# A change to a kernel

A Trainium2 kernel in raw Bass for eight cores. Each change is traced through the code before it is run; then its result is given, and at the end why.

## The inputs

From the reference program:

~~~python
D_MODEL = 1024
BATCH = 8
SEQ = 2048
DEPTH = 1
GRID_W = 64
CTX_LEN = 256
LRU_WIDTH = 1024
LRU_HEADS = 8
LRU_HEAD_DIM = LRU_WIDTH // LRU_HEADS
LRU_C = 8.0
CONV_WIDTH = 4
CONV_PAD_LEFT = 2
CONV_PAD_RIGHT = CONV_WIDTH - 1 - CONV_PAD_LEFT
FOURIER_WIDTH = 512
FOURIER_GROUPS = 4
FOURIER_GROUP_DIM = FOURIER_WIDTH // FOURIER_GROUPS
N_BRANCHES = 2
IN_COLS = 2 * LRU_WIDTH + FOURIER_WIDTH + N_BRANCHES * D_MODEL
D_FF = 4 * D_MODEL
N_MOD = 6
EPS = 1e-6
POS_MAX_PERIOD = 10000.0
def setup_inputs(seed: int = 0) -> dict:
    key = jax.random.key(seed)
    ks = jax.random.split(key, 24)
    f32 = jnp.float32
    nrm = lambda k, shape, fan_in: jax.random.normal(k, shape, f32) * (fan_in ** -0.5)
    u = jax.random.uniform(ks[12], (DEPTH, 2, LRU_WIDTH), f32, minval=0.9, maxval=0.999)
    s = u ** (1.0 / LRU_C)
    lam = jnp.log(s) - jnp.log1p(-s)
    return {
        "x": jax.random.normal(ks[0], (BATCH, SEQ, D_MODEL), f32),
        "c": jax.random.normal(ks[1], (BATCH, D_MODEL), f32),
        "ctx": jax.random.normal(ks[2], (BATCH, CTX_LEN, D_MODEL), f32),
        "c_ctx": jax.random.normal(ks[3], (D_MODEL,), f32),
        "w_mod": nrm(ks[4], (DEPTH, D_MODEL, N_MOD * D_MODEL), D_MODEL),
        "b_mod": 0.01 * jax.random.normal(ks[5], (DEPTH, N_MOD * D_MODEL), f32),
        "g_mix": 1.0 + 0.05 * jax.random.normal(ks[6], (DEPTH, D_MODEL), f32),
        "w_in": nrm(ks[7], (DEPTH, D_MODEL, IN_COLS), D_MODEL),
        "conv_w": nrm(ks[8], (DEPTH, CONV_WIDTH, LRU_WIDTH), CONV_WIDTH),
        "conv_b": 0.01 * jax.random.normal(ks[9], (DEPTH, LRU_WIDTH), f32),
        "w_a": nrm(ks[10], (DEPTH, 2, LRU_HEADS, LRU_HEAD_DIM, LRU_HEAD_DIM), LRU_HEAD_DIM),
        "b_a": 0.01 * jax.random.normal(ks[11], (DEPTH, 2, LRU_WIDTH), f32),
        "w_x": nrm(ks[13], (DEPTH, 2, LRU_HEADS, LRU_HEAD_DIM, LRU_HEAD_DIM), LRU_HEAD_DIM),
        "b_x": 0.01 * jax.random.normal(ks[14], (DEPTH, 2, LRU_WIDTH), f32),
        "lam": lam,
        "w_lru_out": nrm(ks[15], (DEPTH, LRU_WIDTH, D_MODEL), LRU_WIDTH),
        "w_f_out": nrm(ks[16], (DEPTH, FOURIER_WIDTH, D_MODEL), FOURIER_WIDTH),
        "w_out": nrm(ks[17], (DEPTH, D_MODEL, D_MODEL), D_MODEL),
        "g_mlp": 1.0 + 0.05 * jax.random.normal(ks[18], (DEPTH, D_MODEL), f32),
        "w1": nrm(ks[19], (DEPTH, D_MODEL, D_FF), D_MODEL),
        "w2": nrm(ks[20], (DEPTH, D_FF, D_MODEL), D_FF),
        "g_final": 1.0 + 0.05 * jax.random.normal(ks[21], (D_MODEL,), f32),
    }
~~~

## The kernel

This version passes the check below. Parts that the changes do not touch are left out, as marked.

~~~python
import math
import numpy as np
import ml_dtypes
from contextlib import ExitStack
import concourse.bass as bass
import concourse.mybir as mybir
from concourse.bass_utils import run_bass_kernel_spmd
F32 = mybir.dt.float32
BF16 = mybir.dt.bfloat16
AF = mybir.ActivationFunctionType
ALU = mybir.AluOpType
T = 2048
D = 1024
CT = 256
TL = CT + T
# ... lines 16 to 18 left out
GMOD1, GMOD1C, GMOD2, HGT1 = 0, 8, 16, 24
HBA, HBX, HCS, NQ, QQ, EPSC = 32, 48, 64, 80, 81, 82
V_C, V_CC, V_BM, V_GMIX, V_GMLP, V_CW, V_CB, V_BA, V_BX, V_LAM, V_GF = 0, 8, 16, 64, 72, 80, 112, 120, 136, 152, 168
XOFF = [0] + [CT + b * 512 for b in range(4)]
BLEN = [CT, 512, 512, 512, 512]
DOFF = [XOFF, [T] + [b * 512 for b in range(4)]]
BO = (2, 3, 0, 1)
MODN = (1, 3, 3, 3, 2, 2, 2, 0)
UG2 = ((0,), (1,), (2,), (3,), (4,), (5, 6), (7,), ())
FO_C = ((), (0,), (1,), (2,), (3,), (4,), (6,), ())
# ... lines 29 to 34 stand in the diff
    def din(name, shape, dt=F32):
        return nc.dram_tensor(name, shape, dt, kind="ExternalInput").ap()
    x_d = din("x", [4, 128, 8, 512])
    ctx_d = din("ctx", [128, 8, CT])
    pos_d = din("pos", [128, 384])
# ... lines 40 to 49 left out
    w1_d = din("w1", [8, 128, 4, 8, 128])
# ... lines 51 to 58 left out
    x1_d = nc.dram_tensor("x1_scr", [4, 128, 8, 512], F32, kind="Internal").ap()
    banks = [nc.alloc_psum_tensor("bank%d" % i, [128, 512], F32) for i in range(8)]
# ... lines 61 to 64 left out
    def at(name, shape, dt, off):
        n = 2 if dt == BF16 else 4
        for s in shape[1:]:
            n *= s
        assert off % 32 == 0 and off + n <= limit, "%s ends %d over" % (name, off + n - limit)
        return nc.alloc_sbuf_tensor_at(name, shape, dt, offset=off)
# ... lines 71 to 78 left out
    hv = keep("hv", [128, 96], F32)
    ones = keep("ones", [128, 128], F32)
    siluc = keep("siluc", [128, 16], BF16)
    modL = keep("modL", [128, 48], F32)
# ... lines 83 to 86 left out
    hT = keep("hT", [128, 4, 8, 512], BF16)
    R1 = cursor[0]
    R2 = R1 + 64 * KB + 128
    yt = at("yt", [128, 4, 16, 512], BF16, R1)
    xb = [at("xb0", [128, 8, 512], F32, R2 + 40 * KB), at("xb1", [128, 8, 512], F32, R2 + 56 * KB),
          at("xb2", [128, 8, 512], F32, R1), at("xb3", [128, 8, 512], F32, R1 + 16 * KB)]
    xcb = at("xcb", [128, 8, CT], F32, R2 + 72 * KB)
    wma = [at("wma%d" % b, [128, 8, 512], BF16, R1 + (32 + 8 * b) * KB) for b in range(4)]
    pos = at("pos", [128, 384], F32, R2 + 88 * KB)
    rs = [at("rs%d" % i, [128, 512], F32, R2 + (90 + 2 * i) * KB) for i in range(2)]
# ... lines 97 to 99 left out
    Z = at("Z", [128, 8, 4, 256], BF16, R1 + 32 * KB)
# ... lines 101 to 124 left out
    thr, aa = [], []
# ... lines 126 to 129 left out
    mult = [at("mult%d" % d, [128, TL], BF16, o + d * 2 * TL) for d in range(2)]
    o += 4 * TL
    thi = [at("thi%d" % d, [128, TL], BF16, o + d * 2 * TL) for d in range(2)]
# ... lines 133 to 144 left out
    umid = at("umid", [128, 4], BF16, o + 2112)
    wg1 = at("wg1_s", [128, 8, 8, 128], BF16, R2)
# ... lines 147 to 153 stand in the diff
    sq2 = [at("sq2%d" % i, [128, 512], F32, o + (2 + 2 * i) * KB) for i in range(2)]
    acc2 = at("acc2", [128, 512], F32, o + 6 * KB)
    rs2 = at("rs2", [128, 512], F32, o + 8 * KB)
    xn2 = [at("xn2%d" % i, [128, 512], F32, o + (10 + 2 * i) * KB) for i in range(2)]
    pos2 = at("pos2", [128, 384], F32, o + 14 * KB)
    w1 = at("w1_s", [128, 32, 8, 128], BF16, R1)
    hid = at("hid", [128, 32, 512], BF16, R2)
    w2 = at("w2_s", [128, 8, 32, 128], BF16, R2 + 32 * KB)
    x2a = [at("x2a%d" % b, [128, 4, 512], F32, off_h + b * 8 * KB) for b in range(4)]
    x2b = at("x2b", [128, 4, 512], F32, R2 + 96 * KB)
    sq3 = at("sq3", [128, 512], F32, off_hc)
    acc3 = at("acc3", [128, 512], F32, off_hc + 2048)
    es = ExitStack()
    def sem(name):
        return es.enter_context(nc.semaphore(name))
    d_vec, d_pos, d_id, d_four = sem("d_vec"), sem("d_pos"), sem("d_id"), sem("d_four")
    d_x = [sem("d_x%d" % i) for i in range(5)]
    d_wma = [sem("d_wma%d" % i) for i in range(4)]
    d_wf = [sem("d_wf%d" % i) for i in range(4)]
    d_tab = [sem("d_tab%d" % i) for i in range(2)]
    d_wx, d_wy, d_wgt, d_wg2, d_wfo, d_wmb = sem("d_wx"), sem("d_wy"), sem("d_wgt"), sem("d_wg2"), sem("d_wfo"), sem("d_wmb")
    d_wg1 = [sem("d_wg1%d" % i) for i in range(4)]
    d_wlru = [sem("d_wlru%d" % i) for i in range(4)]
    d_wout = [sem("d_wout%d" % i) for i in range(2)]
    d_w1 = [sem("d_w1%d" % i) for i in range(8)]
    d_w2 = [sem("d_w2%d" % i) for i in range(8)]
    d_xp = [sem("d_xp%d" % i) for i in range(2)]
    d_x1s = [sem("d_x1s%d" % i) for i in range(2)]
    d_x1r = [sem("d_x1r%d" % i) for i in range(2)]
    d_out = [sem("d_out%d" % i) for i in range(4)]
# ... lines 184 to 191 stand in the diff
    pe_p, pe_q, pe_ny, a_p, a_ny, v_yf = sem("pe_p"), sem("pe_q"), sem("pe_ny"), sem("a_p"), sem("a_ny"), sem("v_yf")
    pe_f, v_f, a_dg = sem("pe_f"), sem("v_f"), sem("a_dg")
    pe_g, a_g, a_exp, p_sq, a_mult = sem("pe_g"), sem("a_g"), sem("a_exp"), sem("p_sq"), sem("a_mult")
    v_t1, v_bt, v_h, v_hs, p_yl = sem("v_t1"), sem("v_bt"), sem("v_h"), sem("v_hs"), sem("p_yl")
    pe_g2, a_g2, pe_fo, v_t2 = sem("pe_g2"), sem("a_g2"), sem("pe_fo"), sem("v_t2")
    pe_uy, a_uy, pe_mm, v_mm = sem("pe_uy"), sem("a_uy"), sem("pe_mm"), sem("v_mm")
# ... lines 198 to 207 stand in the diff
        ring.append((s, n))
    mods = 0
# ... lines 210 to 233 left out
    def yv(h):
        return yt[:, :, h, :]
    def sp_prog(e):
        e.dma_start(out=vecs[:], in_=vecs_d).then_inc(d_vec, 16)
        e.dma_start(out=pos[:], in_=pos_d).then_inc(d_pos, 16)
        e.dma_start(out=xb[0][:], in_=x_d[2]).then_inc(d_x[0], 16)
        e.dma_start(out=xb[1][:], in_=x_d[3]).then_inc(d_x[1], 16)
        e.wait_ge(d_wma[2], 16)
        e.dma_start(out=xb[2][:], in_=x_d[0]).then_inc(d_x[2], 16)
        e.dma_start(out=xb[3][:], in_=x_d[1]).then_inc(d_x[3], 16)
        e.dma_start(out=xcb[:], in_=ctx_d).then_inc(d_x[4], 16)
# ... lines 245 to 247 left out
        e.dma_start(out=odd[:], in_=odd_d).then_inc(d_four, 16)
        e.wait_ge(a_h, 24)
# ... lines 250 to 267 stand in the diff
                    e.wait_ge(d_x1s[i], 64)
                e.wait_ge(a_h2, 32)
            else:
                for i in range(4):
                    e.wait_ge(v_fin, 8 * (b - 1) + 2 * (i + 1))
                    xx = x2a[b - 1] if i < 2 else x2b
                    j = 2 * (i % 2)
                    e.dma_start(out=out_d[b - 1][:, 2 * i:2 * i + 2, :], in_=xx[:, j:j + 2, :]).then_inc(d_out[i], 16)
# ... lines 276 to 278 left out
            e.dma_start(out=x2a[b][:], in_=x1_d[b][:, 0:4, :]).then_inc(d_x1r[0], 16)
            e.dma_start(out=x2b[:], in_=x1_d[b][:, 4:8, :]).then_inc(d_x1r[1], 16)
        for i in range(4):
            e.wait_ge(v_fin, 24 + 2 * (i + 1))
            xx = x2a[3] if i < 2 else x2b
# ... lines 284 to 287 left out
    def pe_prog(e):
        def norm_sum(n):
            w = CT if n == 4 else 512
            if n >= 2:
                e.wait_ge(a_rt, n - 1)
            for i in range(2):
                e.wait_ge(v_red, 2 * n + i + 1)
                ins = e.matmul(banks[6 + n % 2][:, 0:w], lhsT=ones[:], rhs=red[i][:, 0:w], start=i == 0, stop=i == 1)
                ins.then_inc(pe_sum, 1)
        def in_four(n):
            for g in range(4):
# ... lines 299 to 306 left out
                for k in range(8):
                    if g == 0:
                        e.wait_ge(a_h, 8 * n + k + 1)
                    ins = e.matmul(banks[i % 4][:], lhsT=wf[g][:, k, :], rhs=hT[:, BO[n], k, :], start=k == 0, stop=k == 7)
# ... lines 311 to 351 left out
        def seq_dft(n):
# ... lines 353 to 370 left out
            if kb == 1:
                e.wait_ge(a_p, n + 1)
                for i in range(8):
                    ins = e.matmul(banks[6][:, 0:1], lhsT=Z[:, i, g, 0:128], rhs=alt[:, 0:1], start=i == 0, stop=i == 7)
# ... lines 375 to 393 left out
        def gate2(dc):
            e.wait_ge(d_wg2, 16 * (dc + 1))
            for b in range(4):
                bank = bank_for("g2", 4 * dc + b)
                for k in range(8):
                    ins = e.matmul(bank[:], lhsT=wg2[:, k, :], rhs=hT[:, b, k, :], start=k == 0, stop=k == 7)
                ins.then_inc(pe_g2, 1)
        def four_out(dc, b):
# ... lines 402 to 404 left out
            for k in range(4):
                ins = e.matmul(bank[:], lhsT=wfo[:, k, :], rhs=yfT[:, k, b * 512:(b + 1) * 512], start=k == 0, stop=k == 3)
            ins.then_inc(pe_fo, 1)
        def in_y(h):
            e.wait_ge(d_wy, 16 * (h + 1))
            for b in range(4):
                bank = bank_for("uy", 4 * h + b)
                for k in range(8):
                    ins = e.matmul(bank[:], lhsT=wy[:, k, :], rhs=hT[:, b, k, :], start=k == 0, stop=k == 7)
                ins.then_inc(pe_uy, 1)
        def mod_rest(i):
            e.wait_ge(d_wmb, 16 * (i + 1))
            bank = bank_for("mod", i)
            for c in range(2):
                for k in range(8):
                    ins = e.matmul(bank[:, c:c + 1], lhsT=wmb[:, c, k, :], rhs=siluc[:, k:k + 1], start=k == 0, stop=k == 7)
            ins.then_inc(pe_mm, 1)
# ... lines 422 to 427 stand in the diff
                    e.wait_ge(a_g1, i - 1)
                elif i == 0:
                    e.wait_ge(v_f, 80)
                for k in range(8):
                    ins = e.matmul(banks[4 + i % 2][:], lhsT=wg1[:, dc, k, :], rhs=hT[:, b, k, :], start=k == 0, stop=k == 7)
                ins.then_inc(pe_g1, 1)
# ... lines 434 to 439 stand in the diff
                if b == 0 and dc % 2 == 0:
                    e.wait_ge(d_wlru[dc // 2], 16)
                if i >= 2:
                    e.wait_ge(v_tm, i - 1)
                for k in range(8):
                    ins = e.matmul(banks[i % 2][:], lhsT=wlru[:, dc, k, :], rhs=yt[:, b, k, :], start=k == 0, stop=k == 7)
                ins.then_inc(pe_l, 1)
        def out_proj(b):
            for j in range(8):
# ... lines 449 to 453 left out
                for k in range(8):
                    if j == 0:
                        e.wait_ge(v_mg, 8 * b + k + 1)
                    ins = e.matmul(banks[2 + i % 2][:], lhsT=wout[:, j, k, :], rhs=mg[:, k, :], start=k == 0, stop=k == 7)
                ins.then_inc(pe_o, 1)
        def sum2(b):
            if b == 0:
                e.wait_ge(a_uy, 32)
                e.wait_ge(v_mm, 16)
            if b >= 2:
                e.wait_ge(a_rt2, b - 1)
            e.wait_ge(v_acc2, 7 * (b + 1))
# ... lines 466 to 473 stand in the diff
                e.wait_ge(v_tm, 32)
                e.wait_ge(a_g1, 32)
# ... lines 476 to 482 stand in the diff
            if b == 0:
                e.wait_ge(d_w2[j], 16)
            if i >= 3:
                e.wait_ge(v_2, i - 2)
            elif i == 0:
                e.wait_ge(v_x1, 32)
# ... lines 489 to 495 stand in the diff
            if b == 0:
                e.wait_ge(a_rt2, 4)
            else:
                e.wait_ge(a_rt3, b)
            e.wait_ge(v_acc3, 7 * (b + 1))
            e.matmul(banks[7][:], lhsT=ones[:], rhs=acc3[:], start=True, stop=True).then_inc(pe_s3, 1)
        e.wait_ge(v_ones, 1)
        norm_sum(0)
        norm_sum(1)
        e.wait_ge(a_pre, 1)
        for b in range(4):
            e.wait_ge(d_wma[b], 16)
            for j in range(4):
                for k in range(8):
                    ins = e.matmul(banks[b][:, 2 * j:2 * j + 2], lhsT=wma[b][:, k, j * 128:(j + 1) * 128],
                                   rhs=siluc[:, k:16:8], start=k == 0, stop=k == 7)
# ... lines 512 to 524 stand in the diff
        e.wait_ge(d_four, 48)
        e.wait_ge(a_rt, 5)
# ... lines 527 to 536 left out
        for q in range(4):
            ins = e.matmul(banks[7][0:1, q * 128:(q + 1) * 128], lhsT=umid[:, q:q + 1], rhs=fcm[:, 0:128], start=True,
# ... lines 539 to 576 left out
        gate1(0)
        gate1(1)
# ... lines 579 to 593 stand in the diff
                up(b, f)
                if f == 3:
                    if b == 0:
                        sum2(3)
# ... lines 598 to 602 left out
    def act_prog(e):
        def squares(n):
            src = xcb if n == 4 else xb[n]
            w = CT if n == 4 else 512
            for i in range(2):
# ... lines 608 to 614 stand in the diff
        def root(n):
            w = CT if n == 4 else 512
# ... lines 617 to 624 stand in the diff
            for k in range(8):
                if k % 4 == 0:
                    e.wait_ge(v_xn, 2 * n + k // 4 + 1)
                if n == 4:
                    e.activation(out=hcT[:, k, :], in_=xcb[:, k, :], func=AF.Identity,
                                 scale=hv[:, GMOD1C + k:GMOD1C + k + 1], bias=modC[:, k:k + 1]).then_inc(a_h, 1)
                else:
                    e.activation(out=hT[:, BO[n], k, :], in_=xb[n][:, k, :], func=AF.Identity,
                                 scale=hv[:, GMOD1 + k:GMOD1 + k + 1], bias=modL[:, k:k + 1]).then_inc(a_h, 1)
        def mirror(n):
            for g in range(4):
# ... lines 636 to 639 left out
                e.activation(out=mir[g][:, n * 512:(n + 1) * 512], in_=banks[i % 4][:], func=AF.Identity).then_inc(a_mir, 1)
        def z_out(g):
            for j in range(0, 4, 2):
                e.wait_ge(pe_z, 4 * g + j + 1)
                e.activation(out=Z[:, 2 * j:2 * j + 2, g, :], in_=banks[6][:].rearrange("p (a b) -> p a b", a=2),
                             func=AF.Identity).then_inc(a_z, 1)
        def diag(h):
            if h > 0:
                e.wait_ge(pe_f, 10 * h)
            for k in range(4):
                e.activation(out=dg[:, k, :], in_=identf[:], func=AF.Identity,
                             scale=vecs[:, V_CW + k * 8 + h:V_CW + k * 8 + h + 1]).then_inc(a_dg, 1)
# ... lines 652 to 661 stand in the diff
                p = 10 * h + 5 * d + b
                e.wait_ge(pe_g, 2 * p + 1)
                e.activation(out=thr[d][:, do:do + n], in_=banks[2 * (p % 2)][:, 0:n], func=AF.Tanh, scale=0.5,
                             bias=hv[:, HBA + col:HBA + col + 1]).then_inc(a_g, 1)
                e.wait_ge(pe_g, 2 * p + 2)
# ... lines 667 to 680 stand in the diff
            for b in range(4):
# ... lines 682 to 685 left out
                e.activation(out=g2b[:, b, :], in_=banks[6 + place["g2", i] % 2][:], func=AF.Tanh, scale=0.5).then_inc(a_g2, 1)
# ... lines 687 to 691 left out
                             func=AF.Gelu_apprx_tanh).then_inc(a_uy, 1)
# ... lines 693 to 698 stand in the diff
                    e.wait_ge(a_mult, 16)
                e.wait_ge(pe_g1, i + 1)
                e.activation(out=g1[b % 2][:, dc, :], in_=banks[4 + i % 2][:], func=AF.Tanh, scale=0.5).then_inc(a_g1, 1)
        def squares2(b):
            for j in range(8):
                i = 8 * b + j
                e.wait_ge(v_x1, i + 1)
# ... lines 706 to 731 stand in the diff
                xx = x2a[b] if j < 4 else x2b
                e.wait_ge(v_2, i + 1)
                if j == 0:
                    if b > 0:
                        e.wait_ge(pe_s3, b)
                    e.activation(out=acc3[:], in_=xx[:, j % 4, :], func=AF.Square).then_inc(a_sq3, 1)
                else:
                    if j == 1 and b > 0:
                        e.wait_ge(v_fin, 8 * b)
                    if j > 1:
                        e.wait_ge(v_acc3, 7 * b + j - 1)
# ... lines 743 to 750 stand in the diff
        e.wait_ge(a_pre, 2)
        e.activation(out=hv[:, HCS:HCS + 16], in_=hv[:, HCS:HCS + 16], func=AF.Ln, bias=1.0).then_inc(a_pre, 1)
        e.wait_ge(v_pre, 1)
        squares(0)
        root(0)
        squares(1)
# ... lines 757 to 772 stand in the diff
        for g in range(4):
            z_out(g)
        e.wait_ge(pe_zm, 1)
        e.activation(out=zmid[:], in_=banks[7][0:1, :], func=AF.Identity).then_inc(a_zm, 1)
        diag(1)
        def p_out(n):
# ... lines 779 to 781 left out
            e.activation(out=psb[n % 2][:], in_=banks[6][:], func=AF.Identity).then_inc(a_p, 1)
# ... lines 783 to 811 left out
        gate1(0)
# ... lines 813 to 838 stand in the diff
                e.wait_ge(a_sq, 2 * n + i + 1)
                e.tensor_tensor(out=sq[:, 0:2, 0:w], in0=sq[:, 0:2, 0:w], in1=sq[:, 2:4, 0:w], op=ALU.add).then_inc(v_tree, 1)
                e.wait_ge(v_tree, 2 * n + i + 1)
                if n > 0:
                    e.wait_ge(pe_sum, 2 * (n - 1) + i + 1)
                e.tensor_tensor(out=red[i][:, 0:w], in0=sq[:, 0, 0:w], in1=sq[:, 1, 0:w], op=ALU.add).then_inc(v_red, 1)
        def normalise(n):
# ... lines 846 to 854 stand in the diff
                                op=ALU.mult).then_inc(v_xn, 1)
        def fold(n):
            b = BO[n]
            for g in range(4):
# ... lines 859 to 861 left out
                back = bass.AP(m, 1024 - 512 * b, [[1032, 128], [-1, 512]])
# ... lines 863 to 870 left out
        def x_out(h, b):
            i = 10 * h + b
            e.wait_ge(pe_f, i + 1)
            if h == 0 and b == 0:
                e.wait_ge(p_zero, 4)
            dst = uxcp[:, 2:2 + CT] if b == 4 else uxp[:, 2 + BO[b] * 512:2 + (BO[b] + 1) * 512]
            e.tensor_copy(out=dst, in_=banks[4 + i % 2][:, 0:CT if b == 4 else 512]).then_inc(v_f, 1)
        def conv_out(h, b):
# ... lines 879 to 883 left out
            ins = e.tensor_scalar(out=xc[h % 2][:, XOFF[b]:XOFF[b] + n], in0=bank[:, 0:n], scalar1=cb, scalar2=None,
                                  op0=ALU.add)
            if b == 0:
                ins = e.tensor_scalar(out=xc[h % 2][:, TL:TL + n], in0=bank[:, 0:n], scalar1=cb, scalar2=None, op0=ALU.add)
# ... lines 888 to 904 left out
        def gate_x(h, d):
            e.wait_ge(a_g, 20 * h + 10 * d + 10)
            e.wait_ge(v_f, 10 * h + 10)
            e.scalar_tensor_tensor(out=thi[d][:], in0=thi[d][:], scalar=1.0,
                                   in1=xc[h % 2][:, 0:TL] if d == 0 else xc[h % 2][:, CT:XL],
                                   op0=ALU.add, op1=ALU.mult).then_inc(v_t1, 1)
        def scale_x(h, d):
# ... lines 912 to 914 left out
            e.tensor_tensor(out=thi[d][:], in0=thi[d][:], in1=mult[d][:], op=ALU.mult).then_inc(v_bt, 1)
        def scan(h, d):
# ... lines 917 to 930 stand in the diff
            e.wait_ge(a_g2, i + 1)
            e.scalar_tensor_tensor(out=yt[:, b, 8 + dc, :], in0=g2b[:, b, :], scalar=1.0,
                                   in1=banks[6 + place["fo", i] % 2][:], op0=ALU.add, op1=ALU.mult).then_inc(v_t2, 1)
        def mod_rest(i):
            c0 = 16 + 2 * i
            e.wait_ge(pe_mm, i + 1)
            e.tensor_tensor(out=modL[:, c0:c0 + 2], in0=banks[6 + place["mod", i] % 2][:, 0:2],
                            in1=vecs[:, V_BM + c0:V_BM + c0 + 2], op=ALU.add).then_inc(v_mm, 1)
# ... lines 939 to 944 stand in the diff
                                       op1=ALU.mult).then_inc(v_tm, 1)
# ... lines 946 to 948 left out
                e.tensor_tensor(out=mg[:, dc, :], in0=tm[i % 2][:], in1=yt[:, b, 8 + dc, :], op=ALU.add).then_inc(v_mg, 1)
        def residual(b):
# ... lines 951 to 960 stand in the diff
        def add2(b, j):
            i = 7 * b + j - 1
            e.wait_ge(a_sq2, 8 * b + j + 1)
            if i > 0:
# ... lines 965 to 982 stand in the diff
            if i > 0:
                e.wait_ge(v_acc3, i)
            e.tensor_tensor(out=acc3[:], in0=acc3[:], in1=sq3[:], op=ALU.add).then_inc(v_acc3, 1)
        def residual2(b):
            for j in range(8):
                i = 8 * b + j
                xx = x2a[b] if j < 4 else x2b
# ... lines 990 to 992 left out
                e.scalar_tensor_tensor(out=xx[:, j % 4, :], in0=banks[W2B[i % 3]][:], scalar=modL[:, 40 + j:41 + j],
                                       in1=xx[:, j % 4, :], op0=ALU.mult, op1=ALU.add).then_inc(v_2, 1)
# ... lines 995 to 1003 stand in the diff
                                       in1=sq3[:], op0=ALU.mult, op1=ALU.mult).then_inc(v_fin, 1)
        e.memset(ones[:], 1.0).then_inc(v_ones, 1)
        e.memset(hv[:, NQ:NQ + 1], -0.25)
        e.memset(hv[:, QQ:QQ + 1], 0.25)
        e.memset(hv[:, EPSC:EPSC + 1], EPS)
        e.wait_ge(a_pre, 3)
        e.tensor_scalar(out=hv[:, HBA:HBA + 16], in0=vecs[:, V_BA:V_BA + 16], scalar1=0.5, scalar2=None, op0=ALU.mult)
# ... lines 1011 to 1017 stand in the diff
        for b in range(4):
            vb = V_BM + 4 * b
            e.wait_ge(pe_mod, b + 1)
            e.tensor_tensor(out=modL[:, 4 * b:4 * b + 4], in0=banks[b][:, 0:8:2], in1=vecs[:, vb:vb + 4], op=ALU.add)
            e.tensor_tensor(out=modC[:, 4 * b:4 * b + 4], in0=banks[b][:, 1:8:2], in1=vecs[:, vb:vb + 4],
                            op=ALU.add).then_inc(v_mod, 1)
        e.wait_ge(v_mod, 4)
        e.scalar_tensor_tensor(out=hv[:, GMOD1:GMOD1 + 8], in0=modL[:, 8:16], scalar=1.0, in1=vecs[:, V_GMIX:V_GMIX + 8],
# ... lines 1026 to 1041 stand in the diff
        z_out(0)
        for b in range(5):
            conv_out(0, b)
        z_out(1)
        for b in range(5):
            x_out(1, b)
# ... lines 1048 to 1095 left out
        e.scalar_tensor_tensor(out=hv[:, GMOD2:GMOD2 + 8], in0=modL[:, 32:40], scalar=1.0, in1=vecs[:, V_GMLP:V_GMLP + 8],
                               op0=ALU.add, op1=ALU.mult)
        e.tensor_scalar(out=hv[:, HGT1:HGT1 + 8], in0=modL[:, 16:24], scalar1=0.5, scalar2=None,
                        op0=ALU.mult).then_inc(v_hv2, 1)
# ... lines 1100 to 1102 left out
        norm2(0)
        merge(1)
        residual(1)
        norm2(1)
# ... lines 1107 to 1131 stand in the diff
            e.dma_start(out=wmb[:], in_=wmb_d[i]).then_inc(d_wmb, 16)
        def load_x(h):
# ... lines 1134 to 1152 left out
        def square(h, d):
            e.wait_ge(a_exp, 2 * h + d + 1)
            e.tensor_tensor(out=thr[d][:], in0=aa[d][:], in1=aa[d][:], op=ALU.mult).then_inc(p_sq, 1)
# ... lines 1156 to 1163 stand in the diff
            e.dma_start(out=wf[g][:], in_=win_d[16 + g]).then_inc(d_wf[g], 16)
        e.memset(uxp[:, 0:2], 0.0).then_inc(p_zero, 1)
        e.memset(uxp[:, T + 2:T + 4], 0.0).then_inc(p_zero, 1)
        e.memset(uxcp[:, 0:2], 0.0).then_inc(p_zero, 1)
# ... lines 1168 to 1177 stand in the diff
        load_x(2)
        e.wait_ge(pe_sum, 10)
        load_mod(0)
        for h in range(8):
# ... lines 1182 to 1219 left out
            if h == 7:
                e.wait_ge(v_h, 15)
# ... lines 1222 to 1225 left out
                load_y(h + 1)
            y_lru(h)
# ... lines 1228 to 1240 stand in the diff
            if j == 4:
# ... lines 1242 to 1247 stand in the diff
    with es:
        block = es.enter_context(nc.Block())
# ... lines 1250 to 1300 left out
    w_lru_out, w_f_out, w_out, g_mlp, w1, w2, g_final = f(w_lru_out)[0], f(w_f_out)[0], f(w_out)[0], f(g_mlp)[0], f(w1)[0], f(w2)[0], f(g_final)
# ... lines 1302 to 1319 left out
    shared["w1"] = _groups(w1, 4)
# ... lines 1321 to 1341 left out
~~~

## The check

Each version is built for the chip and then run in the instruction-level simulator with its race detector on. The run must end, and the outputs must be finite and agree with the reference within bounds. A version can fail by a data race, a semaphore race, a deadlock, NaN or inf, wrong values, a read of memory that it has not written, or a refusal by the build. The simulator fills memory that was never written with NaN and refuses most reads of bytes that still belong to an earlier tile. The race detector takes semaphore waits and drains, with what follows from them, as order. Queue order serves between TensorE's matmuls and transposes, except in the row-tile case below; on another engine it does not order a compute instruction's write after an earlier compute instruction's read, whatever the distance. It also counts as data races, when nothing orders them, two engines on one PSUM bank and 32-partition quadrant, reads included; two matmuls from different row tiles of one tiling mode into one bank and quadrant; and two Pool instructions in which different Q7 cores both read or both write the same 16 partitions, the cores being counted from each operand's start partition. A wait on an engine's compute instruction covers its earlier compute instructions. Most reads of SBUF or PSUM bytes last written under another tensor's name are refused, padding included.

## Change 1, to the kernel above

~~~diff
--- before.py
+++ after.py
@@ -29,6 +29,7 @@
 FO_D = ((), (), (), (), (), (5,), (7,), ())
 W1B = (0, 1, 4, 5)
 W2B = (2, 3, 6)
+FORD = tuple(range(8)) + tuple(range(16, 32)) + tuple(range(8, 16))
 KB = 1024
 def build_program():
     nc = bass.Bass("TRN2", target_bir_lowering=False)
@@ -147,7 +148,10 @@
     wlru = at("wlru_s", [128, 8, 8, 128], BF16, R2 + 16 * KB)
     g1 = [at("g1%d" % i, [128, 8, 512], BF16, R2 + (32 + 8 * i) * KB) for i in range(2)]
     wout = at("wout_s", [128, 8, 8, 128], BF16, R2 + 48 * KB)
-    xp = at("xp", [128, 8, 512], F32, R2 + 64 * KB)
+    xp0 = at("xp0", [128, 8, 512], F32, R2 + 64 * KB)
+    xp1 = at("xp1", [128, 8, 512], F32, R1)
+    xp3 = at("xp3", [128, 8, 512], F32, R1 + 16 * KB)
+    xp = [xp0, xp1, xp0, xp3]
     mg = at("mg", [128, 8, 512], BF16, R2 + 80 * KB)
     o = R2 + 88 * KB
     tm = [at("tm%d" % i, [128, 512], BF16, o + 1024 * i) for i in range(2)]
@@ -184,8 +188,8 @@
     d_pos2 = sem("d_pos2")
     a_pre, v_pre, v_ones, p_zero = sem("a_pre"), sem("v_pre"), sem("v_ones"), sem("p_zero")
     pe_mod, v_mod, v_hv = sem("pe_mod"), sem("v_mod"), sem("v_hv")
-    p_add, a_sq, v_tree, v_red, pe_sum, a_rt, v_rs, v_xn, a_h = (
-        sem("p_add"), sem("a_sq"), sem("v_tree"), sem("v_red"), sem("pe_sum"), sem("a_rt"), sem("v_rs"), sem("v_xn"),
+    v_add, a_sq, v_tree, v_red, pe_sum, a_rt, a_rs, v_xn, a_h = (
+        sem("v_add"), sem("a_sq"), sem("v_tree"), sem("v_red"), sem("pe_sum"), sem("a_rt"), sem("a_rs"), sem("v_xn"),
         sem("a_h"))
     pe_u, a_mir, v_fold, v_umid = sem("pe_u"), sem("a_mir"), sem("v_fold"), sem("v_umid")
     pe_z, a_z, v_z, pe_zm, a_zm = sem("pe_z"), sem("a_z"), sem("v_z"), sem("pe_zm"), sem("a_zm")
@@ -198,10 +202,10 @@
     v_hv2 = sem("v_hv2")
     pe_g1, a_g1, pe_l, v_tm, v_mg = sem("pe_g1"), sem("a_g1"), sem("pe_l"), sem("v_tm"), sem("v_mg")
     p_xp, pe_o, v_x1, a_sq2, v_acc2 = sem("p_xp"), sem("pe_o"), sem("v_x1"), sem("a_sq2"), sem("v_acc2")
-    pe_s2, a_rt2, v_rs2, v_xn2, a_h2 = sem("pe_s2"), sem("a_rt2"), sem("v_rs2"), sem("v_xn2"), sem("a_h2")
+    pe_s2, a_rt2, a_rs2, v_xn2, a_h2 = sem("pe_s2"), sem("a_rt2"), sem("a_rs2"), sem("v_xn2"), sem("a_h2")
     pe_1, a_1, v_1 = sem("pe_1"), sem("a_1"), sem("v_1")
     pe_2, v_2, a_sq3, v_acc3 = sem("pe_2"), sem("v_2"), sem("a_sq3"), sem("v_acc3")
-    pe_s3, a_rt3, v_rs3, v_fin = sem("pe_s3"), sem("a_rt3"), sem("v_rs3"), sem("v_fin")
+    pe_s3, a_rt3, a_rs3, v_fin = sem("pe_s3"), sem("a_rt3"), sem("a_rs3"), sem("v_fin")
     ring, place = [], {}
     def piece(kind, i, s, n):
         place[kind, i] = len(ring)
@@ -250,18 +254,26 @@
         e.dma_start(out=ctab[:], in_=ct_d.rearrange("a p k n -> p a k n")).then_inc(d_tab[0], 16)
         e.wait_ge(a_h, 32)
         e.dma_start(out=stab[:], in_=st_d.rearrange("a p k n -> p a k n")).then_inc(d_tab[1], 16)
+        def save(b):
+            for i in range(2):
+                e.wait_ge(v_x1, 8 * b + 4 * (i + 1))
+                e.dma_start(out=x1_d[b][:, 4 * i:4 * i + 4, :], in_=xp[b][:, 4 * i:4 * i + 4, :]).then_inc(d_x1s[i], 16)
         for b in range(4):
             if b == 0:
                 e.wait_ge(p_yl, 8)
                 e.dma_start(out=pos2[:], in_=pos_d).then_inc(d_pos2, 16)
             for i in range(2):
-                if b > 0:
-                    e.wait_ge(v_xn2, 8 * (b - 1) + 4 * (i + 1))
-                    e.wait_ge(d_x1s[i], 16 * b)
-                e.dma_start(out=xp[:, 4 * i:4 * i + 4, :], in_=x_d[b][:, 4 * i:4 * i + 4, :]).then_inc(d_xp[i], 16)
-            for i in range(2):
-                e.wait_ge(v_x1, 8 * b + 4 * (i + 1))
-                e.dma_start(out=x1_d[b][:, 4 * i:4 * i + 4, :], in_=xp[:, 4 * i:4 * i + 4, :]).then_inc(d_x1s[i], 16)
+                if b == 1:
+                    e.wait_ge(v_mg, 8)
+                if b == 2:
+                    e.wait_ge(v_xn2, 4 * (i + 1))
+                    e.wait_ge(d_x1s[i], 16)
+                if b == 3:
+                    e.wait_ge(v_mg, 16)
+                e.dma_start(out=xp[b][:, 4 * i:4 * i + 4, :], in_=x_d[b][:, 4 * i:4 * i + 4, :]).then_inc(d_xp[i], 16)
+            if b > 0:
+                save(b - 1)
+        save(3)
         for b in range(4):
             if b == 0:
                 for i in range(2):
@@ -422,6 +434,8 @@
         def gate1(b):
             for dc in range(8):
                 i = 8 * b + dc
+                if b >= 2 and dc == 2:
+                    sum2(b - 2)
                 if b == 0 and dc % 2 == 0:
                     e.wait_ge(d_wg1[dc // 2], 16)
                 if i >= 2:
@@ -434,6 +448,8 @@
         def lru_out(b):
             for dc in range(8):
                 i = 8 * b + dc
+                if b == 3 and dc == 2:
+                    sum2(2)
                 if b == 0 and dc == 0:
                     e.wait_ge(p_yl, 8)
                     e.wait_ge(a_g, 160)
@@ -466,8 +482,9 @@
             e.matmul(banks[6 + b % 2][:], lhsT=ones[:], rhs=acc2[:], start=True, stop=True).then_inc(pe_s2, 1)
         def up(b, f):
             i = 32 * b + f
-            if b == 0 and f % 4 == 0:
-                e.wait_ge(d_w1[f // 4], 16)
+            ff = FORD[f] if b == 0 else f
+            if b == 0 and ff % 4 == 0:
+                e.wait_ge(d_w1[ff // 4], 16)
             if i >= 4:
                 e.wait_ge(a_1, i - 3)
             elif i == 0:
@@ -476,7 +493,7 @@
             for k in range(8):
                 if f == 0:
                     e.wait_ge(a_h2, 8 * b + k + 1)
-                ins = e.matmul(banks[W1B[i % 4]][:], lhsT=w1[:, f, k, :], rhs=hT[:, b, k, :], start=k == 0, stop=k == 7)
+                ins = e.matmul(banks[W1B[i % 4]][:], lhsT=w1[:, ff, k, :], rhs=hT[:, b, k, :], start=k == 0, stop=k == 7)
             ins.then_inc(pe_1, 1)
         def down(b, j):
             i = 8 * b + j
@@ -489,7 +506,7 @@
                 e.wait_ge(a_rt2, 3)
             for f in range(32):
                 if j == 0:
-                    e.wait_ge(v_1, 32 * b + f + 1)
+                    e.wait_ge(v_1, 32 * b + (FORD.index(f) if b == 0 else f) + 1)
                 ins = e.matmul(banks[W2B[i % 3]][:], lhsT=w2[:, j, f, :], rhs=hid[:, f, :], start=f == 0, stop=f == 31)
             ins.then_inc(pe_2, 1)
         def sum3(b):
@@ -512,13 +529,13 @@
             ins.then_inc(pe_mod, 1)
         in_four(0)
         in_x(0, 0)
+        norm_sum(2)
         in_four(1)
         in_x(0, 1)
-        norm_sum(2)
         norm_sum(3)
+        norm_sum(4)
         in_four(2)
         in_x(0, 2)
-        norm_sum(4)
         in_four(3)
         in_x(0, 3)
         in_x(0, 4)
@@ -579,15 +596,12 @@
         lru_out(0)
         out_proj(0)
         gate1(2)
-        sum2(0)
         lru_out(1)
         out_proj(1)
         gate1(3)
-        sum2(1)
         lru_out(2)
         out_proj(2)
         lru_out(3)
-        sum2(2)
         out_proj(3)
         for b in range(4):
             for f in range(32):
@@ -608,7 +622,7 @@
                 if n == 4:
                     e.wait_ge(d_x[4], 16)
                 else:
-                    e.wait_ge(p_add, 2 * n + i + 1)
+                    e.wait_ge(v_add, 2 * n + i + 1)
                 if 2 * n + i > 0:
                     e.wait_ge(v_red, 2 * n + i)
                 e.activation(out=sq[:, :, 0:w], in_=src[:, 4 * i:4 * i + 4, :], func=AF.Square).then_inc(a_sq, 1)
@@ -617,8 +631,10 @@
             e.wait_ge(pe_sum, 2 * n + 2)
             if n >= 2:
                 e.wait_ge(v_xn, 2 * (n - 1))
-            e.activation(out=rs[n % 2][:, 0:w], in_=banks[6 + n % 2][:, 0:w], func=AF.Sqrt, scale=1.0 / D,
+            e.activation(out=rs[n % 2][:, 0:w], in_=banks[6 + n % 2][:, 0:w], func=AF.Ln, scale=1.0 / D,
                          bias=hv[:, EPSC:EPSC + 1]).then_inc(a_rt, 1)
+            e.wait_ge(a_rt, n + 1)
+            e.activation(out=rs[n % 2][:, 0:w], in_=rs[n % 2][:, 0:w], func=AF.Exp, scale=-0.5).then_inc(a_rs, 1)
         def modulate(n):
             if n == 0:
                 e.wait_ge(v_hv, 2)
@@ -652,10 +668,7 @@
         def gates(h, d):
             col = d * 8 + h
             if h > 0:
-                if d == 0:
-                    e.wait_ge(v_hs, h)
-                else:
-                    e.wait_ge(p_yl, h)
+                e.wait_ge(v_h, 2 * (h - 1) + d + 1)
             for b in range(5):
                 n = BLEN[b]
                 do = DOFF[d][b]
@@ -667,14 +680,15 @@
                 e.activation(out=thi[d][:, do:do + n], in_=banks[2 * (p % 2) + 1][:, 0:n], func=AF.Tanh, scale=0.5,
                              bias=hv[:, HBX + col:HBX + col + 1]).then_inc(a_g, 1)
             e.wait_ge(a_g, 20 * h + 10 * d + 10)
-            if h > 0:
-                e.wait_ge(v_h, 2 * (h - 1) + d + 1)
             e.activation(out=aa[d][:], in_=thr[d][:], func=AF.Exp, scale=hv[:, HCS + col:HCS + col + 1],
                          bias=hv[:, HCS + col:HCS + col + 1]).then_inc(a_exp, 1)
         def root_gate(h, d):
             e.wait_ge(p_sq, 2 * h + d + 1)
             if h > 0:
-                e.wait_ge(v_bt, 2 * (h - 1) + d + 1)
+                if d == 0:
+                    e.wait_ge(v_hs, h)
+                else:
+                    e.wait_ge(p_yl, h)
             e.activation(out=mult[d][:], in_=thr[d][:], func=AF.Sqrt, scale=hv[:, NQ:NQ + 1],
                          bias=hv[:, QQ:QQ + 1]).then_inc(a_mult, 1)
         def gate2(dc):
@@ -693,6 +707,10 @@
         def gate1(b):
             for dc in range(8):
                 i = 8 * b + dc
+                if b >= 2 and dc == 2:
+                    norm2(b - 2)
+                if b >= 2 and dc >= 2:
+                    modulate2(b - 2, dc - 2)
                 if b >= 2:
                     e.wait_ge(v_tm, 8 * (b - 2) + dc + 1)
                 elif b == 1 and dc == 0:
@@ -706,26 +724,29 @@
                 if j == 0:
                     if b > 0:
                         e.wait_ge(pe_s2, b)
-                    e.activation(out=acc2[:], in_=xp[:, j, :], func=AF.Square).then_inc(a_sq2, 1)
+                    e.activation(out=acc2[:], in_=xp[b][:, j, :], func=AF.Square).then_inc(a_sq2, 1)
                 else:
                     if 7 * b + j - 1 >= 2:
                         e.wait_ge(v_acc2, 7 * b + j - 2)
-                    e.activation(out=sq2[j % 2][:], in_=xp[:, j, :], func=AF.Square).then_inc(a_sq2, 1)
+                    e.activation(out=sq2[j % 2][:], in_=xp[b][:, j, :], func=AF.Square).then_inc(a_sq2, 1)
         def norm2(b):
             e.wait_ge(pe_s2, b + 1)
             if b > 0:
                 e.wait_ge(v_xn2, 8 * b)
-            e.activation(out=rs2[:], in_=banks[6 + b % 2][:], func=AF.Sqrt, scale=1.0 / D,
+            e.activation(out=rs2[:], in_=banks[6 + b % 2][:], func=AF.Ln, scale=1.0 / D,
                          bias=hv[:, EPSC:EPSC + 1]).then_inc(a_rt2, 1)
+            e.wait_ge(a_rt2, b + 1)
+            e.activation(out=rs2[:], in_=rs2[:], func=AF.Exp, scale=-0.5).then_inc(a_rs2, 1)
             e.wait_ge(v_hv2, 1)
-            for k in range(8):
-                e.wait_ge(v_xn2, 8 * b + k + 1)
-                e.activation(out=hT[:, b, k, :], in_=xn2[k % 2][:], func=AF.Identity, scale=hv[:, GMOD2 + k:GMOD2 + k + 1],
-                             bias=modL[:, 24 + k:25 + k]).then_inc(a_h2, 1)
+        def modulate2(b, k):
+            e.wait_ge(v_xn2, 8 * b + k + 1)
+            e.activation(out=hT[:, b, k, :], in_=xn2[k % 2][:], func=AF.Identity, scale=hv[:, GMOD2 + k:GMOD2 + k + 1],
+                         bias=modL[:, 24 + k:25 + k]).then_inc(a_h2, 1)
         def relu(b, f):
             i = 32 * b + f
             e.wait_ge(pe_1, i + 1)
-            e.activation(out=hid[:, f, :], in_=banks[W1B[i % 4]][:], func=AF.Relu).then_inc(a_1, 1)
+            ff = FORD[f] if b == 0 else f
+            e.activation(out=hid[:, ff, :], in_=banks[W1B[i % 4]][:], func=AF.Relu).then_inc(a_1, 1)
         def squares3(b):
             for j in range(8):
                 i = 8 * b + j
@@ -743,8 +764,10 @@
                     e.activation(out=sq3[:], in_=xx[:, j % 4, :], func=AF.Square).then_inc(a_sq3, 1)
         def root3(b):
             e.wait_ge(pe_s3, b + 1)
-            e.activation(out=sq3[:], in_=banks[7][:], func=AF.Sqrt, scale=1.0 / D,
+            e.activation(out=sq3[:], in_=banks[7][:], func=AF.Ln, scale=1.0 / D,
                          bias=hv[:, EPSC:EPSC + 1]).then_inc(a_rt3, 1)
+            e.wait_ge(a_rt3, b + 1)
+            e.activation(out=sq3[:], in_=sq3[:], func=AF.Exp, scale=-0.5).then_inc(a_rs3, 1)
         e.wait_ge(d_vec, 16)
         e.activation(out=siluc[:], in_=vecs[:, 0:16], func=AF.Silu).then_inc(a_pre, 1)
         e.activation(out=hv[:, HCS:HCS + 16], in_=vecs[:, V_LAM:V_LAM + 16], func=AF.Exp, scale=-1.0).then_inc(a_pre, 1)
@@ -757,16 +780,16 @@
         root(1)
         modulate(0)
         modulate(1)
+        squares(2)
         mirror(0)
-        squares(2)
+        root(2)
         mirror(1)
-        root(2)
         squares(3)
+        modulate(2)
+        squares(4)
         root(3)
-        modulate(2)
+        root(4)
         modulate(3)
-        squares(4)
-        root(4)
         modulate(4)
         e.wait_ge(d_id, 16)
         diag(0)
@@ -813,26 +836,40 @@
         gate1(1)
         squares2(0)
         gate1(2)
-        norm2(0)
+        modulate2(0, 6)
+        modulate2(0, 7)
         squares2(1)
         gate1(3)
-        norm2(1)
+        modulate2(1, 6)
+        modulate2(1, 7)
         squares2(2)
         norm2(2)
+        for k in range(8):
+            modulate2(2, k)
         squares2(3)
         for b in range(4):
             for f in range(32):
                 relu(b, f)
-                if f == 5:
-                    if b == 0:
-                        norm2(3)
-                    else:
-                        root3(b - 1)
+                if b == 0 and f == 5:
+                    norm2(3)
+                if b == 0 and 6 <= f < 14:
+                    modulate2(3, f - 6)
+                if b > 0 and f == 5:
+                    root3(b - 1)
             squares3(b)
         root3(3)
     def rev(t):
         return bass.AP(t, TL - 1, [[TL, 128], [-1, TL]])
     def vec_prog(e):
+        def add_pos(n):
+            b = BO[n]
+            e.wait_ge(d_pos, 16)
+            e.wait_ge(d_x[n], 16)
+            rows = bass.AP(pos, 8 * b, [[384, 128], [32, 4], [1, 8], [0, 64]])
+            cols = bass.AP(pos, 128, [[384, 128], [64, 4], [0, 8], [1, 64]])
+            for i in range(2):
+                v = xb[n][:, 4 * i:4 * i + 4, :].rearrange("p k (r c) -> p k r c", r=8)
+                e.tensor_tensor(out=v, in0=v, in1=rows if i == 0 else cols, op=ALU.add).then_inc(v_add, 1)
         def reduce(n):
             w = CT if n == 4 else 512
             for i in range(2):
@@ -846,9 +883,9 @@
             w = CT if n == 4 else 512
             r = rs[n % 2]
             xx = xcb if n == 4 else xb[n]
-            e.wait_ge(a_rt, n + 1)
-            e.reciprocal(out=r[:, 0:w], in_=r[:, 0:w]).then_inc(v_rs, 1)
-            e.wait_ge(v_rs, n + 1)
+            e.wait_ge(a_rs, n + 1)
+            if n < 4:
+                e.wait_ge(v_add, 2 * n + 2)
             rb = bass.AP(r, 0, [[512, 128], [0, 4], [1, w]])
             for i in range(2):
                 e.tensor_tensor(out=xx[:, 4 * i:4 * i + 4, :], in0=xx[:, 4 * i:4 * i + 4, :], in1=rb,
@@ -917,14 +954,14 @@
             n = 2 * h + d
             e.wait_ge(v_bt, n + 1)
             if d == 0:
-                e.tensor_tensor_scan(out=thi[0][:], data0=aa[0][:], data1=thi[0][:], initial=0.0, op0=ALU.mult,
+                e.tensor_tensor_scan(out=mult[0][:], data0=aa[0][:], data1=thi[0][:], initial=0.0, op0=ALU.mult,
                                      op1=ALU.add).then_inc(v_h, 1)
             else:
-                e.tensor_tensor_scan(out=rev(thi[1]), data0=rev(aa[1]), data1=rev(thi[1]), initial=0.0, op0=ALU.mult,
+                e.tensor_tensor_scan(out=rev(mult[1]), data0=rev(aa[1]), data1=rev(thi[1]), initial=0.0, op0=ALU.mult,
                                      op1=ALU.add).then_inc(v_h, 1)
         def both(h):
             e.wait_ge(v_h, 2 * h + 2)
-            e.tensor_tensor(out=thi[1][:, 0:T], in0=thi[0][:, CT:TL], in1=thi[1][:, 0:T], op=ALU.add).then_inc(v_hs, 1)
+            e.tensor_tensor(out=mult[1][:, 0:T], in0=mult[0][:, CT:TL], in1=mult[1][:, 0:T], op=ALU.add).then_inc(v_hs, 1)
         def four_out(dc, b):
             i = 4 * dc + b
             e.wait_ge(pe_fo, i + 1)
@@ -939,6 +976,8 @@
         def merge(b):
             for dc in range(8):
                 i = 8 * b + dc
+                if b == 3 and dc >= 3:
+                    normalise2(2, dc - 3)
                 e.wait_ge(a_g1, i + 1)
                 e.wait_ge(pe_l, i + 1)
                 e.scalar_tensor_tensor(out=tm[i % 2][:], in0=g1[b % 2][:, dc, :], scalar=1.0, in1=banks[i % 2][:], op0=ALU.add,
@@ -951,10 +990,9 @@
             for j in range(8):
                 i = 8 * b + j
                 e.wait_ge(pe_o, i + 1)
-                if j % 4 == 0:
-                    e.wait_ge(p_xp, 2 * b + j // 4 + 1)
-                e.scalar_tensor_tensor(out=xp[:, j, :], in0=banks[2 + i % 2][:], scalar=hv[:, HGT1 + j:HGT1 + j + 1],
-                                       in1=xp[:, j, :], op0=ALU.mult, op1=ALU.add).then_inc(v_x1, 1)
+                e.wait_ge(p_xp, i + 1)
+                e.scalar_tensor_tensor(out=xp[b][:, j, :], in0=banks[2 + i % 2][:], scalar=hv[:, HGT1 + j:HGT1 + j + 1],
+                                       in1=xp[b][:, j, :], op0=ALU.mult, op1=ALU.add).then_inc(v_x1, 1)
                 if j >= 2:
                     add2(b, j - 1)
             add2(b, 7)
@@ -965,18 +1003,20 @@
                 e.wait_ge(v_acc2, i)
             e.tensor_tensor(out=acc2[:], in0=acc2[:], in1=sq2[j % 2][:], op=ALU.add).then_inc(v_acc2, 1)
         def norm2(b):
-            e.wait_ge(a_rt2, b + 1)
-            e.reciprocal(out=rs2[:], in_=rs2[:]).then_inc(v_rs2, 1)
-            e.wait_ge(v_rs2, b + 1)
             for k in range(8):
-                i = 8 * b + k
-                if i >= 2:
-                    e.wait_ge(a_h2, i - 1)
-                e.tensor_tensor(out=xn2[k % 2][:], in0=xp[:, k, :], in1=rs2[:], op=ALU.mult).then_inc(v_xn2, 1)
+                normalise2(b, k)
+        def normalise2(b, k):
+            i = 8 * b + k
+            if k == 0:
+                e.wait_ge(a_rs2, b + 1)
+            if i >= 2:
+                e.wait_ge(a_h2, i - 1)
+            e.tensor_tensor(out=xn2[k % 2][:], in0=xp[b][:, k, :], in1=rs2[:], op=ALU.mult).then_inc(v_xn2, 1)
         def square_up(b, f):
             i = 32 * b + f
             e.wait_ge(a_1, i + 1)
-            e.tensor_tensor(out=hid[:, f, :], in0=hid[:, f, :], in1=hid[:, f, :], op=ALU.mult).then_inc(v_1, 1)
+            ff = FORD[f] if b == 0 else f
+            e.tensor_tensor(out=hid[:, ff, :], in0=hid[:, ff, :], in1=hid[:, ff, :], op=ALU.mult).then_inc(v_1, 1)
         def add3(b, j):
             i = 7 * b + j - 1
             e.wait_ge(a_sq3, 8 * b + j + 1)
@@ -995,9 +1035,7 @@
                 if j > 0:
                     add3(b, j)
         def final(b):
-            e.wait_ge(a_rt3, b + 1)
-            e.reciprocal(out=sq3[:], in_=sq3[:]).then_inc(v_rs3, 1)
-            e.wait_ge(v_rs3, b + 1)
+            e.wait_ge(a_rs3, b + 1)
             for j in range(8):
                 xx = x2a[b] if j < 4 else x2b
                 e.scalar_tensor_tensor(out=xx[:, j % 4, :], in0=xx[:, j % 4, :], scalar=vecs[:, V_GF + j:V_GF + j + 1],
@@ -1011,7 +1049,9 @@
         e.tensor_scalar(out=hv[:, HBX:HBX + 16], in0=vecs[:, V_BX:V_BX + 16], scalar1=0.5, scalar2=None, op0=ALU.mult)
         e.tensor_scalar(out=hv[:, HCS:HCS + 16], in0=hv[:, HCS:HCS + 16], scalar1=-4.0, scalar2=None,
                         op0=ALU.mult).then_inc(v_pre, 1)
+        add_pos(0)
         reduce(0)
+        add_pos(1)
         normalise(0)
         reduce(1)
         normalise(1)
@@ -1026,16 +1066,18 @@
                                op0=ALU.add, op1=ALU.mult).then_inc(v_hv, 1)
         e.scalar_tensor_tensor(out=hv[:, GMOD1C:GMOD1C + 8], in0=modC[:, 8:16], scalar=1.0,
                                in1=vecs[:, V_GMIX:V_GMIX + 8], op0=ALU.add, op1=ALU.mult).then_inc(v_hv, 1)
+        add_pos(2)
         reduce(2)
         x_out(0, 0)
+        add_pos(3)
         normalise(2)
+        x_out(0, 1)
         reduce(3)
-        x_out(0, 1)
+        reduce(4)
         normalise(3)
-        reduce(4)
         fold(2)
+        normalise(4)
         x_out(0, 2)
-        normalise(4)
         fold(3)
         x_out(0, 3)
         x_out(0, 4)
@@ -1107,25 +1149,27 @@
         merge(2)
         residual(2)
         merge(3)
-        norm2(2)
+        for k in range(5, 8):
+            normalise2(2, k)
         residual(3)
         for b in range(4):
             for f in range(32):
                 square_up(b, f)
-                if f == 5:
-                    if b == 0:
-                        norm2(3)
-                    else:
-                        final(b - 1)
+                if b == 0 and 5 <= f < 13:
+                    normalise2(3, f - 5)
+                if b > 0 and f == 5:
+                    final(b - 1)
             residual2(b)
         final(3)
     def pool_prog(e):
-        def add_pos(xx, b, s, p):
-            rows = bass.AP(p, 8 * b, [[384, 128], [32, 4], [1, 8], [0, 64]])
-            cols = bass.AP(p, 128, [[384, 128], [64, 4], [0, 8], [1, 64]])
-            for i in range(2):
-                v = xx[:, 4 * i:4 * i + 4, :].rearrange("p k (r c) -> p k r c", r=8)
-                e.tensor_tensor(out=v, in0=v, in1=rows if i == 0 else cols, op=ALU.add).then_inc(s, 1)
+        def add_pos(xx, b):
+            for k in range(8):
+                if k < 4:
+                    p = bass.AP(pos2, 32 * k + 8 * b, [[384, 128], [1, 8], [0, 64]])
+                else:
+                    p = bass.AP(pos2, 128 + 64 * (k - 4), [[384, 128], [0, 8], [1, 64]])
+                v = xx[:, k, :].rearrange("p (r c) -> p r c", r=8)
+                e.tensor_tensor(out=v, in0=v, in1=p, op=ALU.add).then_inc(p_xp, 1)
         def load_mod(i):
             if i > 0:
                 e.wait_ge(pe_mm, i)
@@ -1156,8 +1200,9 @@
         def y_lru(h):
             e.wait_ge(v_hs, h + 1)
             e.wait_ge(a_uy, 4 * h + 4)
-            e.tensor_tensor(out=yv(h), in0=thi[1][:, 0:T].rearrange("p (b t) -> p b t", b=4), in1=yv(h),
+            e.tensor_tensor(out=yv(h), in0=mult[1][:, 0:T].rearrange("p (b t) -> p b t", b=4), in1=yv(h),
                             op=ALU.mult).then_inc(p_yl, 1)
+        e.wait_ge(d_x[0], 16)
         for b in range(4):
             e.dma_start(out=wma[b][:], in_=wma_d[b]).then_inc(d_wma[b], 16)
         for g in range(4):
@@ -1168,10 +1213,6 @@
         e.memset(uxcp[:, CT + 2:CT + 4], 0.0).then_inc(p_zero, 1)
         load_x(0)
         load_gates(0)
-        e.wait_ge(d_pos, 16)
-        for n in range(4):
-            e.wait_ge(d_x[n], 16)
-            add_pos(xb[n], BO[n], p_add, pos)
         load_fo(0)
         load_g2(0)
         load_x(1)
@@ -1228,13 +1269,22 @@
             if mods_before(h + 1, 0) < 16:
                 load_mod(mods_before(h + 1, 0))
         e.wait_ge(d_pos2, 16)
+        def load_up(b):
+            for i in range(2):
+                e.dma_start(out=w1[:, 8 * b + 4 * i:8 * b + 4 * i + 4, :, :], in_=w1_d[2 * b + i]).then_inc(d_w1[2 * b + i], 16)
         for b in range(4):
             e.wait_ge(d_xp[0], 16 * (b + 1))
             e.wait_ge(d_xp[1], 16 * (b + 1))
-            add_pos(xp, b, p_xp, pos2)
-            e.wait_ge(v_mg, 8 * (b + 1))
-            for i in range(2):
-                e.dma_start(out=w1[:, 8 * b + 4 * i:8 * b + 4 * i + 4, :, :], in_=w1_d[2 * b + i]).then_inc(d_w1[2 * b + i], 16)
+            add_pos(xp[b], b)
+            if b == 3:
+                e.wait_ge(d_x1s[0], 32)
+                e.wait_ge(d_x1s[1], 32)
+                e.wait_ge(v_xn2, 16)
+                load_up(0)
+                e.wait_ge(v_mg, 24)
+                load_up(2)
+        e.wait_ge(v_mg, 32)
+        load_up(3)
         for j in range(8):
             if j == 2:
                 e.wait_ge(pe_o, 32)
@@ -1242,6 +1292,7 @@
                 e.wait_ge(v_xn2, 32)
                 e.wait_ge(d_x1s[0], 64)
                 e.wait_ge(d_x1s[1], 64)
+                load_up(1)
             if j == 7:
                 e.wait_ge(a_h2, 32)
             e.dma_start(out=w2[:, j, :, :], in_=w2_d[j]).then_inc(d_w2[j], 16)
~~~

### Trace

1. Inventory, in diff order.
- `FORD` permutes the `f` order of `up`, `relu` and `square_up` for b = 0.
- `xp` becomes `xp0` (R2+64 KB, for b = 0 and 2), `xp1` (R1) and `xp3` (R1+16 KB).
- Semaphores: `p_add` becomes `v_add`; `v_rs`, `v_rs2`, `v_rs3` become `a_rs`, `a_rs2`, `a_rs3`.
- SP: `save(b)` is delayed by one trip; the loads of `xp[b]` get new waits.
- PE: `sum2` moves inside `gate1` and `lru_out`; `norm_sum` moves earlier.
- ACT: Sqrt becomes Ln then Exp(-0.5); `gates` and `root_gate` waits change; `norm2` is split into `modulate2`.
- DVE: `add_pos` is added, reciprocals go, the scan writes `mult`, `normalise2` is interleaved.
- Pool: `add_pos` works per k; `load_up` order is 0, 2, 3, 1.

2. `FORD`. At b = 0, trip 0 has ff = 0, trip 8 has ff = 16, trip 24 has ff = 8, trip 31 has ff = 15. `up`, `relu` and `square_up` all index with `ff`, while `down` waits on `FORD.index(f) + 1`. The `d_w1[ff // 4]` waits run at ff = 0, 4, 16 and so on, each before the first use of its group. The order is consistent.

3. Space. One `w1` row of `f` is 8*128*2 = 2 KB, so `load_up(0)` fills R1 to R1+16 KB (`xp1`), `load_up(1)` fills `xp3`, and `load_up(2)` and `load_up(3)` fill the last 32 KB. `yt[:, b]` is 16*512*2 = 16 KB, so `xp1` lies on `yt[:, 0]` and `xp3` on `yt[:, 1]`. The load of `xp1` waits `v_mg` 8 and that of `xp3` waits `v_mg` 16, which cover the DVE reads and, through `pe_l`, the PE reads. `load_up(2)` and `load_up(3)` wait `v_mg` 24 and 32. Each new name is wholly written by its DMA before `add_pos` reads it.

4. First norms: can the new order deadlock? `squares(2)` needs `v_add` 6 from `add_pos(2)`; `reduce(2)` then gives `v_red` 6; `norm_sum(2)` sits before `in_four(1)`, so `root(2)` runs before `mirror(1)`. `in_x(0, 1)` feeds `x_out(0, 1)`, then `reduce(3)` and `norm_sum(3)`. `squares(4)` follows `modulate(2)`, whose `v_xn` 6 comes from `normalise(2)`, earlier on DVE. `norm_sum(4)` needs `a_rt` 3, already met. No cycle appears.

5. Ln then Exp: exp(-0.5 ln(v)) equals the reciprocal root. `root` waits `a_rt` n+1 between the two, and the DVE waits `a_rs`. The old reciprocal waits are therefore replaced. `rs` reuse is held by `v_xn` 2(n-1), and `rs2` by `v_xn2` 8b.

6. Scan into `mult`. `scan` waits `v_bt`, so `scale_x` has finished reading `mult`. `gates(h, d)` waits the scan of h-1, which frees `thi`, `aa` and, through `a_mult`, `thr`. `root_gate` waits `v_hs` for `mult[0]` and `p_yl` for `mult[1]`, matching the new readers `both` and `y_lru`. The loads that Pool issues after `v_h` 15 are in lines left out, so whether they overlay `mult[0]` cannot be settled here.

7. `normalise2`, `modulate2` and `sum2`. PE does `sum2(0)` in `gate1(2)` at dc = 2, after `out_proj(0)`. ACT has issued `squares2(0)` before its `gate1(2)`, and `norm2(0)` is at dc = 2. DVE runs `norm2(0)` before `merge(1)`; its k = 7 needs `a_h2` 6, issued by ACT at dc = 7, whose tanh wait is only `v_tm` 8. No cycle. In `merge(3)`, `normalise2(2, 0)` follows ACT's `norm2(2)`, which waits `sum2(2)` in `lru_out(3)` at dc = 2; the three earlier merge trips free the banks for PE.

8. Now the semaphores of the `xp` loads. SP issues the b = 0 loads with `.then_inc(d_xp[i], 16)`, and the b = 1 loads after only `e.wait_ge(v_mg, 8)`. Pool waits `d_xp[0]` 16 and 32 in its trips. Question: is load 0 complete, and Pool's wait for 16 over, before load 1 can increment?

9. `v_mg` 8 is the last add of `merge(0)`. That needs `a_g1` 8 and `pe_l` 8, from `gate1(0)` and `lru_out(0)`. The printed waits there are `p_yl` 8, `a_g` 160, weight semaphores and `v_tm`; none names `d_xp`, `p_xp` or `v_x1`. The first consumer of `p_xp` is `residual(0)`, which needs `pe_o`, and `out_proj(0)` needs `v_mg` itself. So `merge(0)` does not depend on load 0.

10. The removed waits were `v_xn2` 8(b-1)+4(i+1) and `d_x1s` 16b. For b = 1 they implied that `add_pos` had consumed load 0. With them gone, loads 0 and 1 may both be in flight on `d_xp[0]`. The DMA page of the Trainium skill says completion is not FIFO per issuing engine, and that two DMAs in flight on one semaphore can fill a count for each other. For example 10 increments of load 0 plus 6 of load 1 meet the 16, and `add_pos(xp[0])` would then read `xp0` early. Sharing the SP queue does not close this.

11. Load 2 waits `v_xn2` 4(i+1) and `d_x1s` 16, which follow `residual(0)`. Is load 1 complete by then? `v_xn2` up to 8 does not depend on load 1, and the issue of `save(0)` does not either. Whether loads 1 and 2 also meet at the wait for 32 turns on what `d_x1s` 16 shows, since SP issues `save(0)` after load 1 on the same queue. Load 3 waits `v_mg` 16; `merge(1)` does not need load 1 either.

12. `d_x1s`. SP waits 16 before load 2 while only `save(0)` has been issued, so that wait is clean. Pool's `e.wait_ge(d_x1s[0], 32)` at b = 3 is meant for `save(1)`, yet SP may already have issued `save(2)` after `v_x1` 20, with no wait for `save(1)` to end. Whether increments of `save(2)` can meet the 32, and `load_up(0)` overwrite `xp1` while `save(1)` reads it, turns on what Pool's `d_xp` waits for 64 already show of `save(1)`, since SP issues load 3 after it. The wait for 64 counts every save and is clean.

13. Legality. Pool's per-k add has SBUF operands of shape [128, 8, 64]; the `pos2` patterns 32*k+8*b and 128+64*(k-4) stay within 384 columns. The DVE `add_pos` takes the patterns Pool used before. `p_xp` now counts 8 per b, and `residual` waits i+1.

14. Weighing. Values, bank use and order among the engines hold where printed. Ranked first is `d_xp`: Pool's wait for 16 can be met by increments of load 1, since nothing orders that load after the wait. The `d_x1s` wait for 32 is only a doubt, met later. The lack of order is structural, so a detector of semaphore races should report it even where the simulated DMAs happen to finish in turn. The forecast is a semaphore race on `d_xp`; the remaining doubt is whether the detector takes DMAs of one queue as ordered.

Verdict before the run: it fails with a semaphore race (chance of passing: 20 in 100).

### Result

The version failed with a semaphore race.

~~~text
SemaphoreRace: SP (I-167) increments semaphore 151:d_xp0 from 16 to 32 and is not ordered after Pool (I-9312)'s wait for it >= 16, which can be met by SP (I-164) (incremented it to 16) and also by this update: on hardware the wait may pass after either.
~~~

## Trying a fix

Step 10 found this fault. SP (I-167) is load 1's increment of d_xp0 from 16 to 32, unordered against Pool (I-9312)'s wait for 16, meant for SP (I-164), load 0. Step 12's `d_x1s` wait for 32 is given an order against `save(2)` too.

~~~diff
--- before.py
+++ after.py
@@ -258,4 +258,6 @@
             for i in range(2):
                 e.wait_ge(v_x1, 8 * b + 4 * (i + 1))
+                if b == 2:
+                    e.wait_ge(d_x1s[i], 32)
                 e.dma_start(out=x1_d[b][:, 4 * i:4 * i + 4, :], in_=xp[b][:, 4 * i:4 * i + 4, :]).then_inc(d_x1s[i], 16)
         for b in range(4):
@@ -263,4 +265,6 @@
                 e.wait_ge(p_yl, 8)
                 e.dma_start(out=pos2[:], in_=pos_d).then_inc(d_pos2, 16)
+            else:
+                e.wait_ge(p_xp, 8 * b)
             for i in range(2):
                 if b == 1:
~~~

With p_xp at 8 * b, Pool has passed both d_xp waits of trip b - 1 before load b is issued. Waiting for 32 orders save(2) after save(1)'s increments. Neither wait closes a cycle: Pool reaches each add with only earlier loads, and save(1) is issued before save(2). No semaphore or space is added. The doubt is a hidden fault, such as the left-out loads after v_h 15, though that point comes before the reported wait. Chance of passing: 82 in 100.

The patched version passed the check.

The run confirms the `d_xp` cure; it does not test the `d_x1s` hunk alone, and the patched version was not run on a chip. The patch cures the fault and keeps the new buffers. It gives up the overlap of load b with load b - 1, since p_xp at 8 * b needs load b - 1 landed. It also makes SP wait for the whole of Pool's add, slightly more than passing its waits. The left-out loads raised no report.

## Why change 1 failed

The deciding rule is a settled one. An increment that a `>=` wait did not count is safe when it is ordered after that wait, or after the increments that the wait counted; load 1's was neither.

Before the change, `e.wait_ge(v_xn2, 8 * (b - 1) + 4 * (i + 1))` gave that order. It held the next load until `residual` had used `p_xp`, hence until Pool had waited. A chip is exposed too: fast engines of a later load can stand in for slow ones still writing. How likely that is was not run.

The trace in hindsight. The forecast was right. Step 10, on steps 8 and 9, decided it.

Step 4's "already met" holds, though it gives no reason: `norm_sum(3)` waits `v_red` 8, which needs `a_sq` 8, and `squares(3)` follows `root(2)` on ACT.

Step 9's list of printed waits leaves out `v_f` 80 and `a_g1` in `gate1(0)`. Neither passes through Pool's `d_xp` wait, so its conclusion stands.

Step 11 omits that SP issues load 3 after `save(1)`, whose `v_x1` 12 needs load 1. Load 3 is open only against the wait for 48.

The `d_x1s` wait for 32 that step 12 names was not reached by the failing run. In the patched version SP waits for 32 on `d_x1s[i]` before `save(2)` can add to it.

Step 14's doubt about DMAs of one queue is settled for loads 0 and 1: the detector did not take their increments as ordered. Step 6 left hidden loads open; the patched version passed with them as they stand.

To carry over. When a change prefetches into new buffers and drops the waits that held the next DMA back, check each wait on the shared DMA semaphore against every load that it does not count. Such a load is safe when it is ordered after the wait, or after the increments that the wait counts.
